# A change to a kernel

A Trainium2 kernel in raw Bass. Each change is traced through the code before it is run; then its result is given, and at the end why.

## The inputs

From the reference program:

~~~python
D_MODEL = 1024
BATCH = 1
SEQ = 512
DEPTH = 1
ATTN_WIDTH = 512
N_HEADS = 8
HEAD_DIM = 64
N_KV_GROUPS = 2
HEADS_PER_GROUP = N_HEADS // N_KV_GROUPS
KV_WIDTH = N_KV_GROUPS * HEAD_DIM
CMP_LEN = 32
CMP_STRIDE = 16
CMP_HIDDEN = 256
SEL_BLOCK = 64
SEL_TOPN = 16
WINDOW = 512
Q_BLOCK = 64
N_BRANCH = 3
ROPE_THETA = 10000.0
SSM_WIDTH = D_MODEL - ATTN_WIDTH
SSM_GROUP = 16
SSM_GROUPS = SSM_WIDTH // SSM_GROUP
SSM_STATE = 64
SSM_CHUNK = 128
DT_MIN = 1e-3
DT_MAX = 1e-1
EPS = 1e-6
IN_WIDTH = ATTN_WIDTH + 6 * KV_WIDTH + ATTN_WIDTH + N_BRANCH * N_HEADS + 2 * SSM_WIDTH
DEPTH_2 = 2
GRID_W = 64
NA_HEADS = 8
NA_HEAD_DIM = 64
NA_WIDTH = NA_HEADS * NA_HEAD_DIM
NA_WIN_R = 8
NA_WIN_C = 16
DA_HEADS = 4
DA_HEAD_DIM = 64
DA_V_DIM = 2 * DA_HEAD_DIM
DA_WIDTH = DA_HEADS * DA_V_DIM
MIX_WIDTH = NA_WIDTH + DA_WIDTH
IN_COLS = 4 * NA_WIDTH + 4 * DA_WIDTH
Q_BLOCK_2 = 128
T5_BUCKETS = 32
T5_MAX_EXACT = 8
T5_MAX_DIST = 128
NORM_EPS = 1e-6
SUBLN_EPS = 1e-5
def setup_inputs(seed=0):
    out = dict(first_inputs(seed))
    for name, value in second_inputs(seed + 1).items():
        if name != "x":
            out[name + "_2"] = value
    return out
def setup_inputs(seed=0):
    import zlib
    import numpy as np
    out = dict(_drawn_inputs(seed))
    spreads = {}
    factors = {'b_ada': 8.0,
     'norm_g': 8.0,
     'q_norm_g': 8.0,
     'k_cmp_norm_g': 8.0,
     'k_slc_norm_g': 8.0,
     'k_win_norm_g': 8.0,
     'cmp_pos_k': 8.0,
     'cmp_pos_v': 5.947,
     'cmp_w1_k': 3.843,
     'cmp_w2_k': 3.819,
     'ssm_a_re': 64.0,
     'ssm_a_im': 51.968,
     'ssm_log_dt': 64.0,
     'ssm_b_re': 64.0,
     'ssm_b_im': 64.0,
     'ssm_c_re': 64.0,
     'ssm_c_im': 60.88,
     'glu_b': 8.0,
     'norm_g_2': 6.3,
     'na_rpb_2': 7.061,
     'lambda_q2_2': 3.301,
     'subln_g_2': 8.0,
     'final_g_2': 28.415}
    for name, (base, spread) in spreads.items():
        noise = np.random.default_rng([zlib.crc32(name.encode()), seed]).standard_normal(out[name].shape)
        drawn = base * np.exp(spread * noise) if base else spread * noise
        out[name] = __import__('jax').numpy.asarray(drawn.astype(out[name].dtype))
    for name, factor in factors.items():
        out[name] = (out[name] * factor).astype(out[name].dtype)
    return out
~~~

## The kernel

This version passes the check below. Parts that the changes do not touch are left out, as marked.

~~~python
import math
from contextlib import ExitStack
import numpy as np
import concourse.bass as bass
from concourse import mybir
T = 512
D = 1024
P = 128
NT = T // P
KD = D // P
AW = 512
NH, HD, NG = 8, 64, 2
CL, CS, NCMP = 32, 16, 32
SG, SC, SN = 32, 16, 64
GP = SG // 2
LC = 8
NCH = T // LC
# ... lines 18 to 23 left out
SLOTS = 2
ARENA = 23664
UNIT = 1024
# ... lines 27 to 29 left out
GELU_A, GELU_B = math.sqrt(2.0 / math.pi), 0.044715
COLS = {}
# ... lines 32 to 39 left out
N_COLS = _lay(COLS, [("a_re", GP), ("a_im", GP), ("log_dt", GP), ("c", KD), ("norm_g", KD), ("b_ada", 2 * KD),
                     ("pos_k", 16), ("pos_v", 16), ("ssm_d", 4), ("glu_b", 4),
                     ("b_re", GP * SC), ("b_im", GP * SC), ("c_re", GP * SC), ("c_im", GP * SC),
                     ("w2_k", 2 * HD), ("w2_v", 2 * HD)])
# ... lines 44 to 48 left out
def build(nc, io):
# ... lines 50 to 54 left out
    ADD, SUB, MUL, MAX, MIN = ALU.add, ALU.subtract, ALU.mult, ALU.max, ALU.min
    ctx = ExitStack()
    with ctx:
        def sb(name, n, parts=P):
            return ctx.enter_context(nc.sbuf_tensor(name, [parts, n], fp32))
        def sb2(name, n, dtype=fp32):
            return second.enter_context(nc.sbuf_tensor(name, [P, n], dtype))
        def sem(name):
            return ctx.enter_context(nc.semaphore(name))
        def cut(view, **dims):
            return view.rearrange("p (" + " ".join(dims) + ") -> p " + " ".join(dims), **dims)
        with ExitStack() as low:
            ring_lo = low.enter_context(nc.sbuf_tensor("ring_lo", [P, SLOTS * SLOT], fp32r))
            x_hi = cut(low.enter_context(nc.sbuf_tensor("x_hi", [P, KD * T], fp32r))[:, :], k=KD, t=T)
        ring = sb("ring", SLOTS * SLOT)
        x_t = sb("x_t", NT * D)
# ... lines 71 to 76 left out
        with ExitStack() as first:
            sb1 = lambda name, n: first.enter_context(nc.sbuf_tensor(name, [P, n], fp32))
# ... lines 79 to 84 left out
            arena = sb1("arena", ARENA)
            cols = sb1("cols", N_COLS)
            cq = sb1("cq", T + NT * AW)
            causal, qr = cq[:, 0:T], cut(cq[:, T:T + NT * AW], i=NT, f=AW)
            csl_pad = cut(sb1("csl_pad", KD * 32)[:, :], k=KD, m=32)
        with ExitStack() as mid:
            sbm = lambda name, n: mid.enter_context(nc.sbuf_tensor(name, [P, n], fp32r))
            hT_r = cut(sbm("hT_r", KD * T)[:, :], k=KD, t=T)
            sbm("mid_gap", D + 5 * GP * (LC + 1) + 3 * GP * SC + 2 * NT * NH + 3 * HD)
            o_hi = cut(sbm("o_hi", 4 * UNIT)[:, :], u=4, n=UNIT)
            a_hi_t = sbm("a_hi", KD * T)
# ... lines 96 to 103 stand in the diff
        v2 = cut(sb2("v2", NT * 512)[:, :], i=NT, f=512)
# ... lines 105 to 113 left out
        bank = [ctx.enter_context(nc.psum_tensor(f"bank{i}", [P, 512], fp32)) for i in range(8)]
# ... lines 115 to 123 left out
        hT = cut(hT_t[:, :], k=KD, t=T)
# ... lines 125 to 134 left out
        u_in = cut(take(SG * NCH), g=SG, n=NCH)
        w_re = take(GP * P)
        w_im = take(GP * P)
        cl = take(SG * (LC + 1) * SC)
        rot_cs = take(2 * GP * NCH)
        rot_c, rot_s = rot_cs[:, 0:GP * NCH], rot_cs[:, GP * NCH:2 * GP * NCH]
        tmp_a = take(2048)
        tmp_b = take(2304)
        tmp_c = take(2048)
# ... lines 144 to 147 left out
        q_tok = cut(uT, i=NT, f=AW)
# ... lines 149 to 153 left out
        cl_tmp = cq[:, 0:GP * (LC + 1) * SC]
        b_st = cut(soft[:, 4 * T:4 * T + SG * SC], g=SG, c=SC)
        qTn = cut(tmp_a, h=4, t=T)
        qTr = cut(tmp_b[:, 0:2048], h=4, t=T)
# ... lines 158 to 165 stand in the diff
        gate_part = cl[:, 4096:4608]
        hid_tok = bb[0:66, 0:512]
        u_again = cut(soft[:, 0:2048], f=4, t=T)
        r8 = soft[:, 4 * T:4 * T + GP * NCH]
        qtmp = soft[:, 5 * T:6 * T]
        ang = tmp_b[:, 0:1184]
        ang2 = tmp_c[:, 0:1184]
        ang3 = tmp_a[:, 0:1184]
# ... lines 174 to 187 left out
        zr, zi, r1, em1, th, s1, s2, s3, fr, fi, hs, r_chunk = (stat(GP) for _ in range(12))
# ... lines 189 to 201 left out
        pw_r, pw_re, pw_im, pw_nim = (cut(pw[:, k * 144:(k + 1) * 144], j=LC + 1, g=GP) for k in range(4))
        bb_re, bb_im, bb_t = (bb[:, k * 256:(k + 1) * 256] for k in range(3))
        hid, hid_t = pw[:, 0:256], pw[:, 256:512]
        spent = cols[:, COLS["b_re"][0]:COLS["c_im"][1]]
        toe = [(0, cut(soft[:, 0:2048], g=16, m=P)), (16, cut(gate_b[:, :], g=8, m=P)), (24, cut(spent, g=8, m=P))]
        def toe_of(g):
            g0, part = toe[0 if g < 16 else 1 if g < 24 else 2]
            return part[:, g - g0, :]
# ... lines 210 to 217 stand in the diff
            "hid_gelu", "kc_done", "kc_ready", "kc_T", "kc_evac", "vc_done", "vblk_ready",
            "v_done", "state_ready", "y_done", "y_evac", "y_out", "y_back", "x_back", "q_stats", "q_rstd", "q_ready",
            "q_T", "q_evac", "y_pre", "y_tanh", "y_gelu", "glu_done", "glu_tanh", "ssm_ready", "cs_done", "cs_taken", "kc_used", "cs_ready",
# ... lines 221 to 227 left out
        arrive = [sem(f"weights_in_{k}") for k in range(SLOTS)]
# ... lines 229 to 251 left out
        CH_U, CH_K, CH_KW, CH_Q, CH_W1, CH_ZS, CH_ZA, CH_GLU, CH_GATE, CH_WO = 2, 3, 4, 5, 6, 8, 9, 10, 11, 13
        def landed(c):
            return 16 * sum(len(chunks[j]) - (j == CH_U) for j in range(c % SLOTS, c + 1, SLOTS))
        def part1(n):
# ... lines 256 to 259 left out
            if n < 8:
                return CH_K, KD, 512, slice(4 * (n - 6), 4 * (n - 5)), slice(256, 512), b_hi[:, n - 4]
# ... lines 262 to 268 stand in the diff
        def p_raw(n):
            c, k, w, ks, cs_, _ = part1(n)
            return slot(c, k, w)[:, ks, cs_]
        def p_lo(n):
            c, k, w, ks, cs_, _ = part1(n)
            o = c % SLOTS * SLOT
            return cut(ring_lo[:, o:o + k * w], k=k, n=w)[:, ks, cs_]
        def p_hi(n):
            _, _, _, ks, cs_, place = part1(n)
            k, w = ks.stop - ks.start, cs_.stop - cs_.start
            return cut(place[:, 0:k * w], k=k, n=w)
# ... lines 280 to 284 left out
        PT_U, PT_KC, PT_KV, PT_KW, PT_Q, PT_ZS, PT_ZA, PT_B2 = 0, 4, 6, 10, 14, 18, 22, 26
# ... lines 286 to 341 left out
            return (probT if k % 4 < 2 else probT_b)[:, k % 2, :]
# ... lines 343 to 348 stand in the diff
                if c >= SLOTS:
                    sp.wait_ge(S["w_free"], c - SLOTS + 1)
                for n, ((k, w, a, b), src) in enumerate(parts):
                    sp.dma_start(slot(c, k, w)[:, :, a:b], src).then_inc(S["u_first"] if (c, n) == (CH_U, 0) else arrive[c % SLOTS], 16)
# ... lines 353 to 358 left out
                elif c == CH_KW:
                    sp.wait_ge(S["proj_evac"], PT_U + 4)
                    sp.dma_start(u_dram.rearrange("(f p) s n -> p f (s n)", p=P), cut(uT, f=4, t=T)).then_inc(S["u_out"], 16)
                    sp.wait_ge(S["u_out"], 16)
# ... lines 363 to 375 stand in the diff
                        sp.dma_start(y_dram[:, t, :].rearrange("(g c) n -> c g n", c=SC),
                                     u_in[t * SC:(t + 1) * SC, :, :]).then_inc(S["y_out"], 16)
                    sp.wait_ge(S["y_done"], 4)
                    sp.dma_start(u_again, u_dram.rearrange("(f p) s n -> p f (s n)", p=P)).then_inc(S["y_back"], 16)
# ... lines 380 to 397 left out
        def _(pool):
            steps = [0]
            def settle(ins):
                ins.then_inc(S["pool_step"], 1)
                steps[0] += 1
                pool.wait_ge(S["pool_step"], steps[0])
            def inv_root(mean, eps, done, of):
                settle(pool.tensor_scalar(of(ss), of(ss), 1.0 / mean, eps, MUL, ADD))
# ... lines 406 to 417 stand in the diff
            pool.wait_ge(S["xT_done"], 2 * NT)
            settle(pool.memset(x2[:, :, :, T - 1:T + 2 * CS], 0.0))
# ... lines 420 to 454 stand in the diff
            pool.wait_ge(S["ssm_ready"], 4)
            for f in range(4, KD):
                settle(pool.tensor_copy(a_hi[:, f, :], hT[:, f, :]))
                pool.tensor_tensor(hT_r[:, f, :], hT[:, f, :], a_hi[:, f, :].bitcast(fp32), SUB).then_inc(S["ssm_lo"], 1)
# ... lines 459 to 472 left out
            def x_rstd(r):
# ... lines 474 to 495 left out
        def _(act):
            steps = [0]
            def settle(ins):
                ins.then_inc(S["act_step"], 1)
                steps[0] += 1
                act.wait_ge(S["act_step"], steps[0])
# ... lines 502 to 528 left out
            def proj(p):
                act.wait_ge(S["proj_done"], p + 1)
# ... lines 531 to 541 stand in the diff
                elif n == 10:
# ... lines 543 to 579 stand in the diff
                for g in range(NG):
                    act.activation(x2[0:HD, s, g, 0:T], src[g * HD:(g + 1) * HD, :], ACT.Copy)
                    ins = act.activation(x2[HD:P, s, g, 0:T - 1], src[g * HD:(g + 1) * HD, 1:T], ACT.Copy)
                ins.then_inc(S["proj_evac"], 1)
                part_hi(8 + s)
            part_hi(10)
# ... lines 586 to 626 stand in the diff
                act.activation(cut(zth[:, f, :], s=LC, n=NCH), src, ACT.Tanh, scale=0.5).then_inc(S["proj_evac"], 1)
# ... lines 628 to 631 left out
            def move_q(i):
                act.wait_ge(S["q_T"], i + 1)
                tok = slice(i * P, (i + 1) * P)
# ... lines 635 to 653 stand in the diff
                        half_ = slice(u * HD, (u + 1) * HD)
                        ins = act.activation(kcT[half_, :, u, :], cut(bank[7][half_, 0:NG * NCMP], g=NG, j=NCMP), ACT.Copy)
# ... lines 656 to 671 left out
            def move_gate(c, part):
                act.wait_ge(S["gate_part" if part else "gate_done"], c + 1)
                dst = gate_part if part else gate_b[:, c * 512:(c + 1) * 512]
# ... lines 675 to 841 left out
        def _(pe):
            def arrived(c):
                pe.wait_ge(arrive[c % SLOTS], landed(c))
            def mm(out, lhsT, rhs, first, last):
                return pe.matmul(out, lhsT, rhs, start=first, stop=last)
# ... lines 847 to 877 left out
            mod_columns(3).then_inc(S["mod_cols"], 1)
            def mm3(out, a, b, k, first, last):
# ... lines 880 to 904 stand in the diff
                            pe.wait_ge(S["proj_evac"], p + i - 3)
                        tok = slice(i * P, (i + 1) * P)
                        for m in range(ks):
                            k = ks * j + m
                            ins = mm3(bank[(p + i) % 4][:, 0:width], (x_hi[:, k, tok], hT_r[:, k, tok]),
                                      (p_hi(n + j)[:, m, :], p_lo(n + j)[:, m, :]), k, k == 0, k == KD - 1)
                        if j == parts - 1:
                            ins.then_inc(S["proj_done"], 1)
                        elif i == NT - 1:
                            ins.then_inc(S["p_used"], 1)
# ... lines 915 to 921 stand in the diff
                proj_T(PT_KC + s, 4 + s)
            proj_tok(PT_KV, 6, 2, 256)
# ... lines 924 to 929 stand in the diff
                    pe.wait_ge(S["wt_evac"], n - 3)
                src = tmp_a if n < 4 else tmp_c
                for a in range(4):
# ... lines 933 to 939 stand in the diff
                if n < 4:
                    pe.wait_ge(S["wt_evac"], n + 5)
                else:
                    pe.wait_ge(S["kk_evac"], n - 3)
# ... lines 944 to 950 left out
            for part, w in enumerate((wr, wi)):
                for g in range(GP):
                    for two in range(2):
# ... lines 954 to 961 stand in the diff
                w = slot(CH_W1 + s, 16, 256)
# ... lines 963 to 969 left out
            for s in range(2):
                for m in range(2):
# ... lines 972 to 977 stand in the diff
            for n in range(4):
                two, q = n % 2, n // 2
                for a in range(8):
                    g = 2 * (8 * q + a) + two
                    w = NCH if a == 7 else 2 * NCH
                    out = bank[4 + n][:, a * NCH:a * NCH + w]
                    wide_ = lambda v: v.rearrange("p g n -> p (g n)")[:, g * NCH:g * NCH + w]
# ... lines 985 to 991 stand in the diff
                if f == 2:
                    pe.wait_ge(S["hid_gelu"], 1)
                    pe.wait_ge(S["y_evac"], 4)
# ... lines 995 to 1329 left out
        def _(dve):
            steps = [0]
            def settle(ins):
                ins.then_inc(S["vec_step"], 1)
                steps[0] += 1
                dve.wait_ge(S["vec_step"], steps[0])
            def tt(out, a, b, op):
                settle(dve.tensor_tensor(out, a, b, op))
            def ts(out, a, s1_, s2_, op0, op1):
                settle(dve.tensor_scalar(out, a, s1_, s2_, op0, op1))
            def stt(out, a, s, b, op0, op1):
                settle(dve.scalar_tensor_tensor(out, a, s, b, op0, op1))
# ... lines 1342 to 1350 left out
            dve.tensor_scalar(csl_pad[:, :, 0], csl, 0.5, None, MUL).then_inc(S["c_silu"], 1)
# ... lines 1352 to 1358 left out
                dve.tensor_scalar(xn[:, i % 2, :], x[:, i, :], rstd[:, i:i + 1], None, MUL).then_inc(S["xn_ready"], 1)
            INV, MAGIC = 1.0 / (2 * math.pi), 1.5 * 2 ** 23
            C1 = 6.28125
            C2 = float(np.float32(round((2 * math.pi - C1) * 2 ** 20) / 2 ** 20))
            C3 = 2 * math.pi - C1 - C2
            def wrap(a, k, shift=0.0):
                ts(k, a, INV, shift * INV, MUL, ADD)
                ts(k, k, MAGIC, None, ADD, ALU.bypass)
                ts(k, k, MAGIC, None, SUB, ALU.bypass)
                for c in (C1, C2, C3):
                    stt(a, k, -c, a, MUL, ADD)
                if shift:
# ... lines 1371 to 1377 stand in the diff
            tt(cut(ang_n, g=GP, n=NCH), wide_b(s2, NCH), mid_b(con("chunk"), GP), MUL)
            ts(ang_h, zi, 0.5, None, MUL, ALU.bypass)
            dve.wait_ge(S["mod_cols"], 1)
# ... lines 1381 to 1383 left out
            settle(dve.tensor_tensor(modA, modA, col("norm_g"), MUL))
# ... lines 1385 to 1406 stand in the diff
            stt(em1, th, 2.0, s2, MUL, MUL)
            ts(r1, em1, 1.0, None, ADD, ALU.bypass)
            settle(dve.memset(pw_r[:, 0, :], 1.0))
# ... lines 1410 to 1423 stand in the diff
            a_re, a_im = col("a_re"), col("a_im")
# ... lines 1425 to 1432 left out
            tt(fi, im, a_re, MUL)
# ... lines 1434 to 1439 stand in the diff
            tt(br3, wide_b(fr, SC), b_re, MUL)
            tt(bt3, wide_b(fi, SC), b_im, MUL)
            tt(br3, br3, bt3, SUB)
# ... lines 1443 to 1448 stand in the diff
                return v[:, 0:n, :].rearrange("p j g -> p g j").unsqueeze(3).to_broadcast([P, GP, n, SC])
# ... lines 1450 to 1477 stand in the diff
                    ins = dve.tensor_tensor_reduce(kc_sb[:, 0:HD], row(a)[:, sl], row(b)[:, sl], 1.0, 0.0, MUL, ADD,
# ... lines 1479 to 1482 left out
            ss3, rs3 = (cut(v[:, 0:48], i=NT, h=12) for v in (ss, rstd))
# ... lines 1484 to 1491 left out
            def squares(src, h, out, place):
                sq = cut(place, i=src.shape[1], h=h, d=HD)
                tt(sq, pairs_of(src, h), pairs_of(src, h), MUL)
                return dve.tensor_reduce(out, sq, AX.X, ADD)
# ... lines 1496 to 1511 left out
            def turn_q(r):
                two = slice(2 * r, 2 * r + 2)
# ... lines 1514 to 1526 left out
            squares(keys_w, NG, ss3[:, :, 10:12], qtmp).then_inc(S["k_stats"], 1)
            dve.wait_ge(S["k_rstd"], 1)
            scale_heads(keys_s, NG, rs3[:, :, 8:10], "ks_g")
# ... lines 1530 to 1537 stand in the diff
            settle(dve.memset(cut(r8, g=GP, n=NCH)[:, :, 0:1], 0.0))
            for hb in range(2):
# ... lines 1540 to 1543 left out
                tt(a1[:, sl], vi, rot_c[:, sl], MUL)
                tt(b1[:, sl], vr, rot_s[:, sl], MUL)
            tt(a0, a0, b0, ADD)
# ... lines 1547 to 1569 stand in the diff
# ... lines 1570 to 1580 left out
            def gelu_in(dst, src):
                tt(dst, src, src, MUL)
# ... lines 1583 to 1588 stand in the diff
            src = cut(hid, s=2, m=2, g=NG, j=NCMP)
            dve.wait_ge(S["y_done"], 4)
# ... lines 1591 to 1593 left out
# ... lines 1594 to 1599 stand in the diff
            dve.wait_ge(S["kc_used"], 1)
            dve.tensor_tensor_reduce(kc_sb[0:64, 0:HD], kc, kc, 1.0, 0.0, MUL, ADD, ss[0:64, 48:49]).then_inc(S["k_stats"], 1)
# ... lines 1602 to 1607 left out
# ... lines 1608 to 1618 stand in the diff
            yf = w_im
# ... lines 1620 to 1625 stand in the diff
            for f in range(4):
                dve.wait_ge(S["proj_evac"], PT_ZA + f + 1)
                dve.scalar_tensor_tensor(zaT[:, f, :], zath[:, f, :], 1.0, zaT[:, f, :], ADD, MUL).then_inc(S["za_ready"], 1)
# ... lines 1629 to 1714 left out
                        dve.scalar_tensor_tensor(xn[:, i % 2, :], x[:, i, :], rstd[:, i:i + 1], gain, MUL, MUL).then_inc(S["xn_ready"], 1)
# ... lines 1716 to 1939 left out
~~~

## The check

Each version is built for the chip and then run in the instruction-level simulator with its race detector on. The run must end, and the outputs must be finite and agree with the reference within bounds. A version can fail by a data race, a semaphore race, a deadlock, NaN or inf, wrong values, a read of memory that it has not written, or a refusal by the build. The simulator fills memory that was never written with NaN and refuses most reads of bytes that still belong to an earlier tile.

## Change 1, to the kernel above

~~~diff
--- before.py
+++ after.py
@@ -96,8 +96,6 @@
             a_hi, b_hi = cut(a_hi_t[:, :], k=KD, t=T), cut(a_hi_t[:, :], u=4, n=UNIT)
             sbm("arena_gap", SG * (LC + 1) * SC + 2 * GP * NCH + 2048 + 2304)
             z_hi = cut(sbm("z_hi", 2 * UNIT)[:, :], u=2, n=UNIT)
-            sbm("cols_gap", ARENA - 21248 + N_COLS + T)
-            qw_hi = cut(sbm("qw_hi", 2 * UNIT)[:, :], u=2, n=UNIT)
         second = ctx.enter_context(ExitStack())
         q_hi, q_lo, k_hi, k_lo = (cut(sb2(n, 4 * T, fp32r)[:, :], h=4, t=T) for n in ("q_hi", "q_lo", "k_hi", "k_lo"))
         bias_ring = cut(sb2("bias_ring", 4 * 1024)[:, :], b=2, j=2048)
@@ -158,8 +156,8 @@
         ksT = cut(rot_c, g=NG, t=T)
         kwT = cut(rot_s, g=NG, t=T)
         kT_all = cut(rot_cs, a=2 * NG, t=T)
-        lo = 2048 + 2048 + 2 * 2048 + 2 * 2304 + 2 * 1024
-        kk = cut(arena[0:SC, lo:lo + SG * P], g=SG, m=P)
+        kk_t = x_t[0:SC, :]
+        kk = cut(kk_t, g=SG, m=P)
         gate_bias = gate_b[0:1, :]
         mod_rows = soft[:, 0:2 * D]
         ada_late = [cut(arena[:, n * SLOT:(n + 1) * SLOT], k=KD, n=512) for n in range(2)]
@@ -210,8 +208,8 @@
         vdup = cut(spent[:, 0:512], k=2, g=NG, m=P)
         vblk = cut(spent[:, 512:1024], g=NG, f=256)
         S = {n: sem(n) for n in (
-            "params_in", "x_in", "u_first", "h_raw", "h_hi", "p_hi", "p_lo", "u0_lo", "p_used", "z_hi", "z_lo", "k_stats", "k_rstd", "x_stats", "x_rstd", "xn_ready", "c_tanh", "c_silu", "ada_done", "mod_row",
-            "tables_in", "za_ready", "gate_part", "gate_moved", "causal_in", "mod_cols", "h_lower", "h_upper", "qk_hi", "gate_done", "gate_ready",
+            "params_in", "x_in", "u_first", "h_raw", "h_hi", "h_read", "p_hi", "p_lo", "p_used", "cl_moved", "k_stats", "k_rstd", "x_stats", "x_rstd", "xn_ready", "c_tanh", "c_silu", "ada_done", "mod_row",
+            "tables_in", "za_ready", "gate_part", "gate_moved", "causal_in", "mod_cols", "h_lower", "qk_hi", "gate_done", "gate_ready",
             "xT_done", "xT_evac", "proj_done", "proj_evac", "w_free", "dt_ready", "zr_ready", "em_ready", "sin_ready",
             "ang_ready", "wt_ready", "wt_done", "wt_evac", "cl_ready", "kk_done", "kk_evac", "toe_in",
             "zeroed", "u_out", "u_back", "hid_evac", "hidT_done", "hid_done", "hid_ready", "hid_tanh",
@@ -262,7 +260,7 @@
             if n < 12:
                 return CH_KW, KD, 280, slice(2 * (n - 8), 2 * (n - 7)), slice(0, 280), b_hi[:, n - 8]
             if n < 16:
-                return CH_Q, KD, 512, slice(2 * (n - 12), 2 * (n - 11)), slice(0, 512), qw_hi[:, n % 2]
+                return CH_Q, KD, 512, slice(2 * (n - 12), 2 * (n - 11)), slice(0, 512), b_hi[:, n - 12]
             f = (n - 16) % 4
             place = b_hi[:, 2 + f % 2] if n < 20 else z_hi[:, f % 2]
             return (CH_ZS if n < 20 else CH_ZA), KD, 512, slice(0, KD), slice(f * P, (f + 1) * P), place
@@ -343,6 +341,10 @@
         block = ctx.enter_context(nc.Block())
         @block.sync
         def _(sp):
+            def send_toe(g0, part):
+                for s in range(LC):
+                    sp.dma_start(part[s * SC:(s + 1) * SC, :, (LC - 1 - s) * SC:P],
+                                 kk[:, g0:g0 + part.shape[1], 0:(s + 1) * SC]).then_inc(S["toe_in"], 16)
             for i in range(NT):
                 sp.dma_start(x[:, i, :], io["x"][i * P:(i + 1) * P, :]).then_inc(S["x_in"], 16)
             for c, parts in enumerate(chunks):
@@ -363,13 +365,13 @@
                     for s in range(LC):
                         sp.dma_start(u_in[s * SC:(s + 1) * SC, :, :],
                                      u_dram[:, LC - 1 - s, :].rearrange("(g c) n -> c g n", c=SC)).then_inc(S["u_back"], 16)
-                elif c == CH_W1:
+                elif c == CH_W1 + 1:
                     sp.wait_ge(S["zeroed"], 2)
-                    sp.wait_ge(S["kk_evac"], 8)
-                    for g0, part in toe:
-                        for s in range(LC):
-                            sp.dma_start(part[s * SC:(s + 1) * SC, :, (LC - 1 - s) * SC:P],
-                                         kk[:, g0:g0 + part.shape[1], 0:(s + 1) * SC]).then_inc(S["toe_in"], 16)
+                    for n in range(2):
+                        sp.wait_ge(S["kk_evac"], 4 * n + 4)
+                        send_toe(*toe[n])
+                elif c == CH_ZS:
+                    send_toe(*toe[2])
                 elif c == CH_ZA:
                     sp.wait_ge(S["y_evac"], 4)
                     for t in range(LC):
@@ -406,12 +408,6 @@
                 pool.tensor_tensor(of(rstd), of(ss), of(mhalf), ALU.pow).then_inc(S[done], 1)
             def by_tile(v):
                 return cut(v[:, 0:48], i=NT, h=12)
-            def part_lo(n):
-                pool.wait_ge(S["p_hi"], n + 1)
-                pool.tensor_tensor(p_lo(n), p_raw(n), p_hi(n).bitcast(fp32), SUB).then_inc(S["p_lo"], 1)
-            def za_lo(f):
-                pool.wait_ge(S["z_hi"], f + 1)
-                pool.tensor_tensor(p_lo(20 + f), p_raw(20 + f), p_hi(20 + f).bitcast(fp32), SUB).then_inc(S["z_lo"], 1)
             settle(pool.memset(mhalf, -0.5))
             pool.wait_ge(S["x_stats"], 1)
             inv_root(D, EPS, "x_rstd", lambda v: v[:, 0:NT])
@@ -420,35 +416,18 @@
             pool.wait_ge(S["params_in"], 32)
             settle(pool.tensor_copy(x2[:, 0, 0, T:T + 2 * CS:2], col("pos_k")))
             pool.tensor_copy(x2[:, 1, 0, T:T + 2 * CS:2], col("pos_v")).then_inc(S["zeroed"], 1)
-            for k in range(4, KD):
-                pool.wait_ge(S["h_hi"], k + 1)
-                pool.tensor_tensor(hT_r[:, k, :], hT[:, k, :], x_hi[:, k, :].bitcast(fp32), SUB).then_inc(S["h_upper"], 1)
-            for n in range(1, 4):
-                part_lo(n)
+            pool.wait_ge(S["mod_cols"], 1)
             settle(pool.memset(soft[:, 0:2048], 0.0))
             settle(pool.memset(gate_b[:, :], 0.0))
-            for n in range(4, 12):
-                part_lo(n)
-            pool.wait_ge(S["cl_ready"], 1)
+            pool.wait_ge(S["cl_ready"], 2)
             pool.memset(spent, 0.0).then_inc(S["zeroed"], 1)
-            part_lo(12)
             pool.wait_ge(S["k_stats"], 1)
             inv_root(HD, EPS, "k_rstd", lambda v: by_tile(v)[:, :, 8:12])
-            for n in range(13, 16):
-                part_lo(n)
             for r in range(2):
                 pool.wait_ge(S["q_stats"], r + 1)
                 inv_root(HD, EPS, "q_rstd", lambda v: by_tile(v)[:, 2 * r:2 * r + 2, 0:8])
-            part_lo(16)
-            part_lo(17)
-            za_lo(0)
-            za_lo(1)
-            part_lo(18)
-            part_lo(19)
             pool.wait_ge(S["k_stats"], 2)
             inv_root(HD, EPS, "k_rstd", lambda v: v[0:NG * NCMP, 48:49])
-            za_lo(2)
-            za_lo(3)
             pool.wait_ge(S["proj_done"], PT_ZA + 4)
             for i in range(NT):
                 pool.dma_start(x[:, i, :], io["x"].rearrange("(r c) f -> c r f", r=GROWS)[16 * i:16 * (i + 1)]).then_inc(S["x_back"], 16)
@@ -531,11 +510,11 @@
                 return bank[p % 4]
             def part_hi(n):
                 c = part1(n)[0]
-                if n < 2:
+                if n == 1:
                     act.wait_ge(S["u_first"], 16)
                 else:
                     act.wait_ge(arrive[c % SLOTS], landed(c))
-                if 4 <= n < 8:
+                if 5 <= n < 8:
                     act.wait_ge(S["proj_done"], PT_U + n - 3)
                 elif n in (8, 9):
                     act.wait_ge(S["proj_done"], PT_KC + n - 7)
@@ -543,37 +522,35 @@
                     act.wait_ge(S["p_used"], 1)
                 elif n == 11:
                     act.wait_ge(S["proj_done"], PT_KV + 4)
-                elif n in (12, 13):
-                    act.wait_ge(S["cl_ready"], 1)
-                elif n in (14, 15):
-                    act.wait_ge(S["p_used"], n - 9)
+                elif n in (12, 13, 14):
+                    act.wait_ge(S["p_used"], n - 10)
+                elif n == 15:
+                    act.wait_ge(S["proj_done"], PT_KW + 4)
                 elif n in (16, 17):
                     act.wait_ge(S["v_done"], 1)
                 elif n in (18, 19):
                     act.wait_ge(S["proj_done"], PT_ZS + n - 17)
+                elif n in (20, 21):
+                    act.wait_ge(S["y_done"], 4)
+                elif n in (22, 23):
+                    act.wait_ge(S["proj_done"], PT_ZA + n - 21)
                 act.activation(p_hi(n), p_raw(n), ACT.Copy).then_inc(S["p_hi"], 1)
-            def za_hi(f):
-                act.wait_ge(arrive[CH_ZA % SLOTS], landed(CH_ZA))
-                if f < 2:
-                    act.wait_ge(S["y_done"], 4)
-                else:
-                    act.wait_ge(S["proj_done"], PT_ZA + f - 1)
-                act.activation(p_hi(20 + f), p_raw(20 + f), ACT.Copy).then_inc(S["z_hi"], 1)
+            part_hi(1)
             for k in range(KD):
                 act.wait_ge(S["h_raw"], k + 1)
                 act.activation(x_hi[:, k, :], hT[:, k, :], ACT.Copy).then_inc(S["h_hi"], 1)
-                if k == 3:
-                    part_hi(0)
-            for n in range(1, 4):
+            for n in range(2, 5):
                 part_hi(n)
             for f in range(4):
-                if f == 2:
-                    act.wait_ge(S["ang_ready"], 1)
-                    act.activation(ang3, ang, ACT.Sin).then_inc(S["sin_ready"], 1)
-                    act.activation(ang2, ang2, ACT.Sin).then_inc(S["sin_ready"], 1)
                 src = proj(PT_U + f)[:, :].rearrange("p (n s) -> p s n", s=LC)
                 act.activation(cut(uT[:, f * T:(f + 1) * T], s=LC, n=NCH), src, ACT.Copy).then_inc(S["proj_evac"], 1)
-                part_hi(4 + f)
+                if f:
+                    part_hi(4 + f)
+            act.wait_ge(S["ang_ready"], 1)
+            act.activation(ang3[:, 0:160], ang[:, 0:160], ACT.Sin).then_inc(S["sin_ready"], 1)
+            act.activation(ang2[:, 0:160], ang2[:, 0:160], ACT.Sin).then_inc(S["sin_ready"], 1)
+            act.activation(rot_s, ang[:, 160:1184], ACT.Sin).then_inc(S["sin_ready"], 1)
+            act.activation(rot_c, ang2[:, 160:1184], ACT.Sin).then_inc(S["sin_ready"], 1)
             act.wait_ge(S["zeroed"], 1)
             for s in range(2):
                 src = proj(PT_KC + s)
@@ -586,41 +563,45 @@
             for i in range(NT):
                 src = proj(PT_KV + i)
                 act.activation(kvs[:, i, :], src[:, 0:256], ACT.Copy).then_inc(S["proj_evac"], 1)
-            part_hi(11)
+            for n in range(11, 15):
+                part_hi(n)
             for i in range(NT):
                 src = proj(PT_KW + i)
                 act.activation(kvw[:, i, :], src[:, 0:280], ACT.Copy).then_inc(S["proj_evac"], 1)
-            for n in range(8):
-                act.wait_ge(S["wt_done"], n + 1)
-                dst = w_re if n < 4 else w_im
-                act.activation(dst[:, (n % 4) * 512:(n % 4 + 1) * 512], bank[4 + n % 4][:, :], ACT.Copy).then_inc(S["wt_evac"], 1)
-            part_hi(12)
-            for n in range(8):
-                act.wait_ge(S["kk_done"], n + 1)
-                two, q = n % 2, n // 2
-                dst = cut(arena[0:SC, lo:lo + SG * P], q=4, a=4, b=2, m=P)[:, q, :, two, :]
-                act.activation(dst, cut(bank[4 + n % 4][0:SC, :], a=4, m=P), ACT.Copy).then_inc(S["kk_evac"], 1)
-            for n in range(13, 16):
-                part_hi(n)
+            part_hi(15)
+            act.wait_ge(S["wt_ready"], 1)
+            for part, v in enumerate((bb_re, bb_im)):
+                for two in range(2):
+                    act.activation(b_st.rearrange("p (g u) c -> p g u c", u=2)[part * SN:(part + 1) * SN, :, two, :],
+                                   cut(v[two * SN:(two + 1) * SN, :], g=GP, c=SC), ACT.Copy).then_inc(S["cl_moved"], 1)
+            def move_cl(part):
+                act.wait_ge(S["cl_ready"], part + 1)
+                cl5 = cl.rearrange("p (g u m) -> p g u m", g=GP, u=2)
+                for two in range(2):
+                    act.activation(cl5[part * SN:(part + 1) * SN, :, two, :],
+                                   cut(cl_tmp[two * SN:(two + 1) * SN, :], g=GP, m=(LC + 1) * SC), ACT.Copy).then_inc(S["cl_moved"], 1)
+            move_cl(0)
+            move_cl(1)
             for i in range(NT):
                 src = proj(PT_Q + i)
                 if i == 0:
                     act.wait_ge(S["u_out"], 16)
                 act.activation(q_tok[:, i, :], src[:, :], ACT.Copy).then_inc(S["proj_evac"], 1)
+            for n in range(8):
+                act.wait_ge(S["wt_done"], n + 1)
+                dst = w_re if n < 4 else w_im
+                act.activation(dst[:, (n % 4) * 512:(n % 4 + 1) * 512], bank[4 + n % 4][:, :], ACT.Copy).then_inc(S["wt_evac"], 1)
+            for n in range(8):
+                act.wait_ge(S["kk_done"], n + 1)
+                two, q = n % 2, n // 2
+                dst = cut(kk_t, q=4, a=4, b=2, m=P)[:, q, :, two, :]
+                act.activation(dst, cut(bank[4 + n % 4][0:SC, :], a=4, m=P), ACT.Copy).then_inc(S["kk_evac"], 1)
             act.wait_ge(S["lam_dot"], 1)
             act.activation(lam_t, lam_t, ACT.Exp).then_inc(S["lam_exp"], 1)
             for s in range(2):
                 act.wait_ge(S["hid_done"], s + 1)
                 act.activation(hid_tok[:, s * 256:(s + 1) * 256], bank[s][0:66, 0:256], ACT.Copy).then_inc(S["hid_evac"], 1)
-            part_hi(16)
-            part_hi(17)
-            for n in range(4):
-                act.wait_ge(S["y_done"], 4)
-                two, q = n % 2, n // 2
-                dst = u_in.rearrange("p (q a b) n -> p q a b n", q=2, b=2)[:, q, :, two, :]
-                act.activation(dst, cut(bank[4 + n][:, :], a=8, n=NCH), ACT.Copy).then_inc(S["y_evac"], 1)
-            za_hi(0)
-            za_hi(1)
+                part_hi(16 + s)
             def move_zs(f):
                 src = proj(PT_ZS + f)[:, :].rearrange("p (n s) -> p s n", s=LC)
                 act.activation(cut(zsT[:, f, :], s=LC, n=NCH), src, ACT.Copy, scale=0.5)
@@ -635,19 +616,26 @@
                 act.activation(qTn[:, :, tok], cut(bank[4][:, :], h=4, t=P), ACT.Copy)
                 act.activation(qTr[:, :, tok], cut(bank[5][:, :], h=4, t=P), ACT.Copy)
                 act.activation(kT_all[:, :, tok], cut(bank[6][:, :], a=2 * NG, t=P), ACT.Copy).then_inc(S["q_evac"], 1)
-            for f in range(4):
+            for f in range(2):
                 move_zs(f)
-                if f < 2:
-                    part_hi(18 + f)
-                if f == 1:
-                    act.wait_ge(S["hid_ready"], 1)
-                    act.activation(hid_t, hid_t, ACT.Tanh, scale=GELU_A).then_inc(S["hid_tanh"], 1)
+                part_hi(18 + f)
+            act.wait_ge(S["hid_ready"], 1)
+            act.activation(hid_t, hid_t, ACT.Tanh, scale=GELU_A).then_inc(S["hid_tanh"], 1)
+            for n in range(4):
+                act.wait_ge(S["y_done"], 4)
+                two, q = n % 2, n // 2
+                dst = u_in.rearrange("p (q a b) n -> p q a b n", q=2, b=2)[:, q, :, two, :]
+                act.activation(dst, cut(bank[4 + n][:, :], a=8, n=NCH), ACT.Copy).then_inc(S["y_evac"], 1)
+            part_hi(20)
+            part_hi(21)
+            for f in range(2, 4):
+                move_zs(f)
             act.wait_ge(S["proj_evac"], PT_KW + 4)
             act.activation(cut(gates, i=NT, f=24), kvw[:, :, 256:280], ACT.Tanh, scale=0.5).then_inc(S["gate_tanh"], 1)
             for i in range(NT):
                 move_za(i)
                 if i < 2:
-                    za_hi(2 + i)
+                    part_hi(22 + i)
                 if i == 0:
                     act.wait_ge(S["kc_T"], 1)
                     for u in range(2):
@@ -880,25 +868,28 @@
                 mm(out, a[0], b[0], first, False)
                 mm(out, a[1], b[0], False, False)
                 return mm(out, a[0], b[1], False, last)
-            def part_ready(n):
-                if n == 0:
-                    pe.wait_ge(S["u0_lo"], 1)
-                elif n < 20:
-                    pe.wait_ge(S["p_lo"], n)
-                else:
-                    pe.wait_ge(S["z_lo"], n - 19)
             def proj_T(p, n):
                 if p >= 4:
                     pe.wait_ge(S["proj_evac"], p - 3)
-                part_ready(n)
+                out = bank[p % 4][:, :]
                 for k in range(KD):
-                    if p == 0:
-                        pe.wait_ge(S["h_lower" if k < 4 else "h_upper"], k % 4 + 1)
-                    ins = mm3(bank[p % 4][:, :], (p_hi(n)[:, k, :], p_lo(n)[:, k, :]), (x_hi[:, k, :], hT_r[:, k, :]), k, k == 0, k == KD - 1)
+                    if k == 0:
+                        pe.wait_ge(S["p_hi"], n)
+                    if p == 1:
+                        pe.wait_ge(S["h_hi"], k + 1)
+                    mm(out, p_hi(n)[:, k, :], x_hi[:, k, :], k == 0, False)
+                for k in range(KD):
+                    if k == 0:
+                        pe.wait_ge(S["p_lo"], n)
+                    mm(out, p_lo(n)[:, k, :], x_hi[:, k, :], False, False)
+                for k in range(KD):
+                    if p == 1:
+                        pe.wait_ge(S["h_lower"], k + 1)
+                    ins = mm(out, p_hi(n)[:, k, :], hT_r[:, k, :], False, k == KD - 1)
                 ins.then_inc(S["proj_done"], 1)
             def proj_tok(p, n, parts, width):
                 for j in range(parts):
-                    part_ready(n + j)
+                    pe.wait_ge(S["p_lo"], n + j)
                     ks = KD // parts
                     for i in range(NT):
                         if j == 0:
@@ -915,7 +906,14 @@
             def used(p):
                 pe.wait_ge(S["proj_done"], p)
                 pe.sem_inc(S["w_free"], 1)
-            for f in range(4):
+            pe.wait_ge(S["u_first"], 16)
+            for k in range(KD):
+                pe.wait_ge(S["h_raw"], k + 1)
+                ins = mm(bank[0][:, :], p_raw(0)[:, k, :], hT[:, k, :], k == 0, k == KD - 1)
+                if k < KD - 1:
+                    ins.then_inc(S["h_read"], 1)
+            ins.then_inc(S["proj_done"], 1)
+            for f in range(1, 4):
                 proj_T(PT_U + f, f)
             used(PT_U + 4)
             for s in range(2):
@@ -924,6 +922,8 @@
             used(PT_KV + 4)
             proj_tok(PT_KW, 8, 4, 280)
             used(PT_KW + 4)
+            proj_tok(PT_Q, 12, 4, 512)
+            used(PT_Q + 4)
             pe.wait_ge(S["wt_ready"], 1)
             for n in range(8):
                 if n >= 4:
@@ -933,7 +933,7 @@
                     g = 4 * (n % 4) + a
                     ins = pe.transpose(bank[4 + n % 4][:, a * P:(a + 1) * P], src[:, g * P:(g + 1) * P], ident)
                 ins.then_inc(S["wt_done"], 1)
-            pe.wait_ge(S["cl_ready"], 1)
+            pe.wait_ge(S["cl_moved"], 8)
             cl3 = cut(cl, g=SG, m=(LC + 1) * SC)
             for n in range(8):
                 two, q = n % 2, n // 2
@@ -954,8 +954,6 @@
                         ins = mm(bank[4 + 2 * part + g // 8][two * SN:(two + 1) * SN, (g % 8) * NCH:(g % 8 + 1) * NCH],
                                  w[:, g, two * SN:(two + 1) * SN], u_in[:, 2 * g + two, :], True, True)
             ins.then_inc(S["v_done"], 1)
-            proj_tok(PT_Q, 12, 4, 512)
-            used(PT_Q + 4)
             for s in range(2):
                 arrived(CH_W1 + s)
                 pe.wait_ge(S["proj_evac"], PT_Q + 3 + s)
@@ -972,6 +970,8 @@
                     o = 2 * s + m
                     ins = pe.transpose(bank[0][:, o * 66:(o + 1) * 66], hid_tok[:, o * P:(o + 1) * P], ident[0:66, 0:66])
             ins.then_inc(S["hidT_done"], 1)
+            for f in range(2):
+                proj_T(PT_ZS + f, 16 + f)
             pe.wait_ge(S["toe_in"], 16 * LC * len(toe))
             pe.wait_ge(S["state_ready"], 1)
             st = cut(tmp_c, g=SG, n=NCH)
@@ -985,7 +985,7 @@
                     mm(out, toe_of(g), wide_(u_in), True, False)
                     ins = mm(out, cl3[:, g, SC:SC + P], wide_(st), False, True)
                 ins.then_inc(S["y_done"], 1)
-            for f in range(4):
+            for f in range(2, 4):
                 if f == 2:
                     pe.wait_ge(S["hid_ready"], 1)
                 proj_T(PT_ZS + f, 16 + f)
@@ -1371,7 +1371,7 @@
                     ts(a, a, shift, None, ADD, ALU.bypass)
                 ts(a, a, 3.1415925, -3.1415925, MIN, MAX)
             wrap(zi, s2)
-            ang_p, ang_n, ang_h = ang[:, 0:144], ang[:, 144:1168], ang[:, 1168:1184]
+            ang_p, ang_h, ang_n = ang[:, 0:144], ang[:, 144:160], ang[:, 160:1184]
             tt(cut(ang_p, j=LC + 1, g=GP), wide_b(con("power"), GP), mid_b(zi, LC + 1), MUL)
             ts(s2, zi, float(LC), None, MUL, ALU.bypass)
             wrap(s2, s3)
@@ -1385,22 +1385,23 @@
             dve.wait_ge(S["xT_evac"], 2 * NT)
             for k in range(KD):
                 dve.tensor_scalar(hT[:, k, :], hT[:, k, :], modA[:, k:k + 1], modS[:, k:k + 1], MUL, ADD).then_inc(S["h_raw"], 1)
-            for k in range(4):
-                if k == 1:
-                    dve.wait_ge(S["p_hi"], 1)
-                    dve.tensor_tensor(p_lo(0), p_raw(0), p_hi(0).bitcast(fp32), SUB).then_inc(S["u0_lo"], 1)
+            def part_lo(n):
+                dve.wait_ge(S["p_hi"], n)
+                dve.tensor_tensor(p_lo(n), p_raw(n), p_hi(n).bitcast(fp32), SUB).then_inc(S["p_lo"], 1)
+            part_lo(1)
+            for k in range(KD):
                 dve.wait_ge(S["h_hi"], k + 1)
+                if k < KD - 1:
+                    dve.wait_ge(S["h_read"], k + 1)
+                else:
+                    dve.wait_ge(S["proj_done"], 1)
                 dve.tensor_tensor(hT_r[:, k, :], hT[:, k, :], x_hi[:, k, :].bitcast(fp32), SUB).then_inc(S["h_lower"], 1)
-            wrap(ang[:, 0:1168], ang2[:, 0:1168])
-            settle(dve.tensor_copy(ang2, ang))
-            k2 = ang3
-            ts(k2, ang2, INV, 0.25, MUL, ADD)
-            ts(k2, k2, MAGIC, None, ADD, ALU.bypass)
-            ts(k2, k2, MAGIC, None, SUB, ALU.bypass)
-            for c in (C1, C2, C3):
-                stt(ang2, k2, -c, ang2, MUL, ADD)
-            ts(ang2, ang2, math.pi / 2, 3.1415925, ADD, MIN)
-            dve.tensor_scalar(ang2, ang2, -3.1415925, None, MAX).then_inc(S["ang_ready"], 1)
+            part_lo(2)
+            part_lo(3)
+            wrap(ang[:, 0:1184], ang2[:, 0:1184])
+            stt(ang2, ang, -1.0, ang, MUL, MAX)
+            dve.tensor_scalar(ang2, ang2, -1.0, math.pi / 2, MUL, ADD).then_inc(S["ang_ready"], 1)
+            part_lo(4)
             dve.wait_ge(S["em_ready"], 1)
             ts(s2, th, -1.0, 1.0, MUL, ADD)
             settle(dve.reciprocal(s2, s2))
@@ -1410,14 +1411,13 @@
             for j in range(1, LC + 1):
                 tt(pw_r[:, j, :], pw_r[:, j - 1, :], r1, MUL)
             settle(dve.tensor_copy(r_chunk, pw_r[:, LC, :]))
+            part_lo(5)
             dve.wait_ge(S["sin_ready"], 2)
             sn, cn = ang3, ang2
             tt(pw_re, pw_r, cut(cn[:, 0:144], j=LC + 1, g=GP), MUL)
             tt(pw_im, pw_r, cut(sn[:, 0:144], j=LC + 1, g=GP), MUL)
             ts(pw_nim, pw_im, -1.0, None, MUL, ALU.bypass)
-            settle(dve.tensor_copy(rot_c, cn[:, 144:1168]))
-            settle(dve.tensor_copy(rot_s, sn[:, 144:1168]))
-            tt(s2, sn[:, 1168:1184], sn[:, 1168:1184], MUL)
+            tt(s2, sn[:, 144:160], sn[:, 144:160], MUL)
             tt(s3, em1, cn[:, GP:2 * GP], MUL)
             stt(s3, s2, -2.0, s3, MUL, ADD)
             im = pw_im[:, 1, :]
@@ -1434,6 +1434,7 @@
             tt(s2, s3, a_im, MUL)
             tt(fi, fi, s2, SUB)
             tt(fi, fi, hs, MUL)
+            part_lo(6)
             dve.wait_ge(S["tables_in"], 32)
             b_re, b_im = (cut(col(n), g=GP, c=SC) for n in ("b_re", "b_im"))
             br3, bi3, bt3 = (cut(v, g=GP, c=SC) for v in (bb_re, bb_im, bb_t))
@@ -1443,6 +1444,7 @@
             tt(bi3, wide_b(fr, SC), b_im, MUL)
             tt(bt3, wide_b(fi, SC), b_re, MUL)
             tt(bi3, bi3, bt3, ADD)
+            part_lo(7)
             def four(v, n, inner):
                 return v.rearrange("p (g j c) -> p g j c", g=GP, j=n, c=inner)
             def powers(v, n):
@@ -1450,28 +1452,31 @@
             def over(v, n):
                 return cut(v, g=GP, c=SC).unsqueeze(2).to_broadcast([P, GP, n, SC])
             wa, wb, wc = four(tmp_a, LC, SC), four(tmp_b[:, 0:2048], LC, SC), four(tmp_c, LC, SC)
+            dve.wait_ge(S["sin_ready"], 4)
             tt(wa, powers(pw_re, LC), over(bb_re, LC), MUL)
             tt(wb, powers(pw_im, LC), over(bb_im, LC), MUL)
+            part_lo(8)
             tt(wa, wa, wb, SUB)
+            part_lo(9)
             tt(wc, powers(pw_re, LC), over(bb_im, LC), MUL)
             tt(wb, powers(pw_im, LC), over(bb_re, LC), MUL)
+            part_lo(10)
             dve.tensor_tensor(wc, wc, wb, ADD).then_inc(S["wt_ready"], 1)
             c_re, c_im = col("c_re"), col("c_im")
             ca, cb = four(cl_tmp, LC + 1, SC), four(tmp_b, LC + 1, SC)
-            cl5 = cl.rearrange("p (g u j c) -> p g u j c", g=GP, u=2, j=LC + 1, c=SC)
             tt(ca, powers(pw_re, LC + 1), over(c_re, LC + 1), MUL)
+            part_lo(11)
             tt(cb, powers(pw_im, LC + 1), over(c_im, LC + 1), MUL)
-            for two in range(2):
-                half_ = slice(two * SN, (two + 1) * SN)
-                tt(cl5[0:SN, :, two], ca[half_], cb[half_], SUB)
+            part_lo(12)
+            dve.tensor_tensor(ca, ca, cb, SUB).then_inc(S["cl_ready"], 1)
+            part_lo(13)
+            dve.wait_ge(S["cl_ready"], 1)
+            tt(cb, powers(pw_re, LC + 1), over(c_im, LC + 1), MUL)
+            dve.wait_ge(S["cl_moved"], 6)
             tt(ca, powers(pw_nim, LC + 1), over(c_re, LC + 1), MUL)
-            tt(cb, powers(pw_re, LC + 1), over(c_im, LC + 1), MUL)
-            for two in range(2):
-                half_ = slice(two * SN, (two + 1) * SN)
-                tt(cl5[SN:P, :, two], ca[half_], cb[half_], SUB)
-                for part, v in enumerate((br3, bi3)):
-                    settle(dve.tensor_copy(b_st.rearrange("p (g u) c -> p g u c", u=2)[part * SN:(part + 1) * SN, :, two, :], v[half_]))
-            dve.sem_inc(S["cl_ready"], 1)
+            part_lo(14)
+            dve.tensor_tensor(ca, ca, cb, SUB).then_inc(S["cl_ready"], 1)
+            part_lo(15)
             for l in range(LAYERS):
                 sl = slice(l * HD, (l + 1) * HD)
                 for m, (a, b) in enumerate((("lq1", "lk1"), ("lq2", "lk2"))):
@@ -1530,8 +1535,12 @@
             scale_heads(keys_w, NG, rs3[:, :, 10:12], "kw_g")
             turn_k(keys_s)
             turn_k(keys_w)
+            dve.wait_ge(S["cl_moved"], 8)
+            for r in range(2):
+                dve.wait_ge(S["proj_evac"], PT_Q + 2 * r + 2)
+                squares(q_tok[:, 2 * r:2 * r + 2], NH, ss3[:, 2 * r:2 * r + 2, 0:8],
+                        cq[:, T + 1024 * r:T + 1024 * (r + 1)]).then_inc(S["q_stats"], 1)
             dve.wait_ge(S["v_done"], 1)
-            dve.wait_ge(S["toe_in"], 16 * LC * len(toe))
             H = GP * NCH // 2
             a0, a1, b0, b1, c0, c1 = (v[:, k * 1024:(k + 1) * 1024] for v in (tmp_a, tmp_b, tmp_c) for k in range(2))
             settle(dve.tensor_copy(cut(r8, g=GP, n=NCH), wide_b(r_chunk, NCH)))
@@ -1547,23 +1556,21 @@
             tt(a1, a1, b1, SUB)
             settle(dve.tensor_tensor_scan(c0, r8, a0, 0.0, MUL, ADD))
             settle(dve.tensor_tensor_scan(c1, r8, a1, 0.0, MUL, ADD))
+            part_lo(16)
             tt(a0, c0, rot_c, MUL)
             tt(a1, c1, rot_s, MUL)
             tt(b0, c1, rot_c, MUL)
             tt(b1, c0, rot_s, MUL)
             v3 = [cut(v, g=GP, n=NCH) for v in (a0, a1, b0, b1, c0, c1)]
-            settle(dve.memset(tmp_c, 0.0))
+            part_lo(17)
             st4 = tmp_c.rearrange("p (g u n) -> p g u n", g=GP, u=2)
+            settle(dve.memset(st4[:, :, :, 0:1], 0.0))
             for two in range(2):
                 half_ = slice(two * SN, (two + 1) * SN)
                 tt(st4[0:SN, :, two, 1:NCH], v3[0][half_, :, 0:NCH - 1], v3[1][half_, :, 0:NCH - 1], SUB)
                 tt(st4[SN:P, :, two, 1:NCH], v3[2][half_, :, 0:NCH - 1], v3[3][half_, :, 0:NCH - 1], ADD)
             dve.sem_inc(S["state_ready"], 1)
-            for r in range(2):
-                dve.wait_ge(S["proj_evac"], PT_Q + 2 * r + 2)
-                squares(q_tok[:, 2 * r:2 * r + 2], NH, ss3[:, 2 * r:2 * r + 2, 0:8], r8).then_inc(S["q_stats"], 1)
-                dve.wait_ge(S["q_stats"], r + 1)
-            for r in range(2):
+            def queries(r):
                 dve.wait_ge(S["q_rstd"], r + 1)
                 scale_heads(q_tok[:, 2 * r:2 * r + 2], NH, rs3[:, 2 * r:2 * r + 2, 0:8], "q_g")
                 turn_q(r).then_inc(S["q_ready"], 1)
@@ -1583,6 +1590,9 @@
                 ts(dst, dst, GELU_B, 1.0, MUL, ADD)
             gelu_in(hid_t, hid)
             dve.tensor_tensor(hid_t, hid_t, hid, MUL).then_inc(S["hid_ready"], 1)
+            part_lo(18)
+            part_lo(19)
+            queries(0)
             dve.wait_ge(S["hid_tanh"], 1)
             stt(hid, hid_t, 1.0, hid, ADD, MUL)
             ts(hid, hid, 0.5, None, MUL, ALU.bypass)
@@ -1594,6 +1604,8 @@
             ins.then_inc(S["hid_gelu"], 1)
             settle(dve.memset(vblk, 0.0))
             settle(dve.memset(kcT, 0.0))
+            queries(1)
+            part_lo(20)
             dve.wait_ge(S["kc_done"], 1)
             kc = kc_sb[0:64, 2 * HD:3 * HD]
             dve.tensor_copy(kc, bank[5][0:64, 0:HD]).then_inc(S["kc_used"], 1)
@@ -1608,11 +1620,13 @@
             dve.wait_ge(S["k_rstd"], 2)
             stt(kc_sb[0:64, 0:HD], kc, rstd[0:64, 48:49], row("kc_g")[0:64, :], MUL, MUL)
             dve.tensor_copy(kc_sb[0:64, HD:2 * HD], kc_sb[0:64, 0:HD]).then_inc(S["kc_ready"], 1)
+            part_lo(21)
             dve.wait_ge(S["gate_tanh"], 1)
             ts(gates, gates, 0.5, 0.5, MUL, ADD)
             dve.wait_ge(S["proj_evac"], PT_ZS + 4)
             stt(w_re, xn_t[:, 0:2048], 1.0, w_re, ADD, MUL)
             dve.wait_ge(S["y_back"], 32)
+            part_lo(22)
             for f in range(4):
                 o = COLS["ssm_d"][0] + f
                 stt(yT[:, f, :], u_again[:, f, :], cols[:, o:o + 1], yT[:, f, :], MUL, ADD)
@@ -1620,6 +1634,7 @@
             ug = u_in.rearrange("p g n -> p (g n)")
             gelu_in(ug, yf)
             dve.tensor_tensor(ug, ug, yf, MUL).then_inc(S["y_pre"], 1)
+            part_lo(23)
             dve.wait_ge(S["y_tanh"], 1)
             stt(yf, ug, 1.0, yf, ADD, MUL)
             dve.tensor_scalar(yf, yf, 0.5, None, MUL).then_inc(S["y_gelu"], 1)
~~~

### Trace

1. The diff, in order.
- `qw_hi` and `cols_gap` go; parts 12..15 move to `b_hi[:, n - 12]`.
- `kk` moves from `arena` at `lo` (16 partitions, 4096 columns) to `kk_t = x_t[0:SC, :]`.
- Semaphores: `h_read` and `cl_moved` come in; `u0_lo`, `z_hi`, `z_lo` and `h_upper` go.
- SP: `send_toe` runs at chunk 7 (tables 0 and 1) and chunk 8 (table 2).
- Pool: all `part_lo` work leaves; a wait on `mod_cols` comes in; `spent` is cleared at `cl_ready` 2.
- ACT: part 0 has no split. Four Sin calls write `ang3`, `ang2`, `rot_s`, `rot_c`. ACT moves `b_st` and `cl`, and evacuates kk into `kk_t`. The za splits join `p_hi`.
- PE: projection 0 is plain fp32. `proj_T` makes three passes. Q comes before wt and kk; ZS 0 and 1 come before y.
- DVE: takes `part_lo` 1..23, a new cosine argument, cl without partition moves, q squares in `cq`, and `queries(r)` later.

2. Layout, from the allocation stack. `low` allocates `ring_lo` (SLOTS * SLOT columns), then `x_hi` (KD * T = 4096), and closes. `ring` (the same SLOTS * SLOT columns) and `x_t` (NT * D = 4096) follow at the same level. So `ring_lo` lies on `ring`, and `x_hi` lies exactly on `x_t`. Pool reloads `x` only after `pool.wait_ge(S["proj_done"], PT_ZA + 4)`, which agrees with `x_hi` being needed until then. In `mid`, `o_hi` covers arena 0..4096, `b_hi` covers 4096..8192 (`w_re`, `w_im`), and the gap 8192..19200 is cl, rot, tmp_a and tmp_b. `z_hi` is 19200..21248, which is `tmp_c`. The old `lo` = 2048+2048+4096+4608+2048 = 14848 was `tmp_a`.

3. Projection 0. PE waits `h_raw` k+1, reads `hT[:, k]`, and increments `h_read` for k = 0..6; k = 7 increments `proj_done`. DVE overwrites `hT` with `hT_r` after `h_hi` k+1 and `h_read` k+1, and for k = 7 after `proj_done` 1. Both readers are finished each time. Part 0 stays raw in its slot. This closes.

4. Split counts. ACT issues parts 1, 2..4, 5..7, 8..10, 11..14, 15, 16, 17, 18, 19, 20, 21, 22, 23 in order, so `p_hi` reaches n exactly at part n. DVE calls `part_lo` 1..23 in order, so `p_lo` n means part n. `p_used` is 1 after KV j=0 and 2, 3, 4 after KW j=0, 1, 2, so parts 12, 13, 14 wait for 2, 3, 4, the readers of `b_hi` 0, 1, 2. Part 15 waits for `PT_KW + 4`. The counts hold.

5. Could this lock? `part_lo(11)` precedes DVE's wait for `cl_moved` 6. KW can therefore finish, part 15 splits, and ACT reaches its `wt_ready` wait. ACT makes 4 b_st moves, then 2 in `move_cl(0)` after `cl_ready` 1: total 6. DVE then rewrites `ca`, raises `cl_ready` 2, and `move_cl(1)` makes 8. `part_lo(15)` releases Q. Later, `part_lo(16)` on DVE needs `hid_evac` s=0 on ACT and chunk 8. Chunk 8 needs the first W1 freed; the toe sends before it need `kk_evac` 8 and `zeroed` 2, both earlier. `part_lo(20)` needs `y_evac`, hence `y_done`, which DVE has already waited for. Part 22 needs ZA 0, which needs part 20. No cycle appears in the printed lines.

6. Trigonometry. `stt(ang2, ang, -1.0, ang, MUL, MAX)` gives |a|, and the next line gives pi/2 - |a|; its sine is cos a. `ang_p`, `ang_h`, `ang_n` occupy 0:144, 144:160 and 160:1184, matching the four Sin ranges. Before `tmp_b` is overwritten DVE waits `sin_ready` 4. Closed.

7. cl and q buffers. `cl_tmp` is cq[0:2304]; the q squares use cq[512:1536] and cq[1536:2560] after `cl_moved` 8. The st memset clears column 0 and the four tt lines fill 1..63. Both close. The new Pool wait on `mod_cols` precedes clearing `soft[:, 0:2048]`, which is `mod_rows`, already transposed by then. The users of `gate_bias` are left out.

8. Toeplitz source. The first four kk evacuations are q = 0, 1, covering groups 0..15; `send_toe(*toe[0])` waits for 4. The other tables follow 8. The destination `cut(kk_t, q=4, a=4, b=2, m=P)` fills all 4096 columns of partitions 0..15. So the toe data itself is right.

9. Who else needs those bytes? By step 2, `kk_t` is partitions 0..15 of `x_hi`, for every k and t. `x_hi` was written once by `act.activation(x_hi[:, k, :], hT[:, k, :], ACT.Copy)`. The kk evacuation runs in the middle:
`act.activation(dst, cut(bank[4 + n % 4][0:SC, :], a=4, m=P), ACT.Copy).then_inc(S["kk_evac"], 1)`.
Could every `x_hi` reader be finished? U, KC, KV, KW and Q are, being ahead of kk on PE. ZS and ZA are not: PE issues `proj_T(PT_ZS + f, 16 + f)` after `hidT_done`, and that runs `mm(out, p_hi(n)[:, k, :], x_hi[:, k, :], k == 0, False)` for k = 0..7.

10. Do the new bytes always arrive first? `proj_T(PT_ZS, 16)` waits `p_hi` 16. ACT's part 16 follows, on its own queue, eight evacuations. The Trainium skill states that ScalarE's queue is strict FIFO. It also warns that same-engine order is not a data fence. However, `part_hi(16)` also waits for `v_done`, and sits behind the first `hid_done` wait; the PE work for those follows PE's wait for `kk_evac` 8. No printed line rewrites `x_hi` between kk and ZS; the `x` reload comes after ZA. ZS therefore reads kk for features k*128 + 0..15 in each of eight chunks: 128 of 1024 features.

11. Size of the error. For those rows the hi product uses kk[p, k*512 + t] instead of h, in both the `p_hi` and `p_lo` passes; only the small residual `hT_r` is still right. zsT and zaT become wrong by an amount comparable with an eighth of the contraction, for every token. They gate the SSM and attention halves, so the outputs move. kk is finite and fully written, so neither NaN nor an unwritten read follows.

12. Could a race come before it? Writes of `kk_t` follow `kk_done`, which PE raises after its Q matmuls, so the earlier `x_hi` reads are ordered. SP's DMA reads and PE's `x_hi` reads are both reads. The x reload follows ZA, beyond `toe_in`. In the old order kk lay in `tmp_a`/`tmp_b`, guarded by the removed DVE `toe_in` wait; dropping that wait is sound since `kk` left there.

13. Remaining places. y uses banks 4..7 while ZS 0 and 1 use banks 2 and 3, and ZS 2 waits `hid_ready` before bank 0. `z_hi` in `tmp_c` is rewritten after `y_done` 4, when `st` is dead. The scratch of `turn_q` is in left-out lines. None of these outranks step 9, which happens on every schedule. The forecast is a run that ends, with finite but wrong outputs because `kk` overwrites `x_hi`.

Verdict before the run: it gives wrong values (chance of passing: 5 in 100).

### Result

The version read memory that it had not written, or went out of bounds.

~~~text
RuntimeError: Attempt to read data for sbuf tensor x_hi (id: 7) accessed memory that's potentially conflicting with
  - x_t (line 59, 
~~~

## Trying a fix

Step 9 found it. `x_hi` (id 7) is the tensor being read; line 59, the `return` of `sb`, belongs to `x_t`, through which `kk_t` is written; the message is cut there. `kk` returns to `tmp_a`/`tmp_b`, with DVE's `toe_in` wait.

~~~diff
--- before.py
+++ after.py
@@ -157,5 +157,6 @@
         kwT = cut(rot_s, g=NG, t=T)
         kT_all = cut(rot_cs, a=2 * NG, t=T)
-        kk_t = x_t[0:SC, :]
+        lo = 2048 + 2048 + 2 * 2048 + 2 * 2304 + 2 * 1024
+        kk_t = arena[0:SC, lo:lo + SG * P]
         kk = cut(kk_t, g=SG, m=P)
         gate_bias = gate_b[0:1, :]
@@ -1542,4 +1543,5 @@
                         cq[:, T + 1024 * r:T + 1024 * (r + 1)]).then_inc(S["q_stats"], 1)
             dve.wait_ge(S["v_done"], 1)
+            dve.wait_ge(S["toe_in"], 16 * LC * len(toe))
             H = GP * NCH // 2
             a0, a1, b0, b1, c0, c1 = (v[:, k * 1024:(k + 1) * 1024] for v in (tmp_a, tmp_b, tmp_c) for k in range(2))
~~~

Columns 14848 to 18944 lie in `tmp_a`/`tmp_b`, below `tmp_c` at 19200. `wt_done` 8 and `cl_ready` 2 precede the writes, and `toe_in` 384 precedes their reuse. The new risk is a lock: the last table follows chunk 8, which likely needs only the first W1 freed, and `part_lo(16)` already needs chunk 8. A second fault in the reordered work remains possible, but a pass is likelier. Chance of passing: 77 in 100.

The patched version passed the check.

The pass bears out the cause: with `kk` off `x_t`, the refused read is gone. The patch cures the fault; it was not run on a chip. It gives up the new home of `kk`, and the scan on DVE again waits for all three tables. The forecast's "likely needs only the first W1 freed" rested on left-out lines; the pass shows no lock. The scratch of `turn_k`, which DVE runs before the restored wait, is also in left-out lines; that it stays off `kk` rests on the pass.

## Why change 1 failed

The deciding rule is the stated check: most reads of bytes last written through another tensor are refused, whatever finite values lie there. That two tensors share the bytes follows from the allocation stack in the code. Before the change the only printed write through `x_t` after the split was Pool's reload, held behind `proj_done` at `PT_ZA + 4`, while `kk` sat in `tmp_a` and `tmp_b` behind DVE's `toe_in` wait. A chip would be harmed too: by the code, 128 of 1024 feature rows in the high operand would hold kk values (not run).

The trace in hindsight. Steps 2, 9 and 10 found the fault. Step 11 went wrong with "kk is finite and fully written, so neither NaN nor an unwritten read follows". It asked only whether the bytes had been written at all, not under which tensor's name. The check says that the simulator "refuses most reads of bytes that still belong to an earlier tile", and step 9 already had the last write through `x_t` and the read through `x_hi`. With the printed message that settles the class: the run stops at the read, before any output can be compared. Step 13 repeated the assumption with "a run that ends, with finite but wrong outputs". The wrong values of step 11 describe what a chip would compute, not what this check reports first. Step 12's remark that dropping the `toe_in` wait is sound held only while `kk` lay elsewhere; the patched version moves `kk` back and restores the wait with it.

To carry over. When a change moves scratch onto a tensor whose bytes another named tensor shares, list the later reads under the other name; if one follows the new write, with no write under its own name in between, this simulator refuses most such reads before wrong values can show.
